# A change to a kernel

A Trainium2 kernel in raw Bass. Each change is traced through the code before it is run; then its result is given, and at the end why.

## The inputs

From the reference program:

~~~python
D_MODEL = 1024
BATCH = 1
SEQ = 512
DEPTH = 1
DEC_BATCH = 8
DEC_SEQ = 4
PAST_LEN = 1024
PAGE_SIZE = 128
D_A = D_MODEL // 2
G_A = 4
C_G = D_A // G_A
CHUNK = 128
HEAD_DIM = 64
H_G = 8
GROUPS = ((128, 1), (512, 4), (2048, 16))
N_GROUPS = 3
N_HEADS_B = H_G * N_GROUPS
D_QKV = N_HEADS_B * HEAD_DIM
D_B_OUT = H_G * HEAD_DIM
N_KEYS = 129
SUB_BLOCK = 128
ROT_DIM = HEAD_DIM // 4
ROPE_THETA = 500000.0
D_FF = 4 * D_MODEL
D_PLE = 256
D_IN = 2 * D_A + 3 * D_QKV + 2 * D_MODEL
EPS = 1e-6
NEG = -1e30
kernel_name = "gated_gmlp_dilated_attn_decoder_step"
_drawn_inputs = setup_inputs
def setup_inputs(seed: int = 0) -> dict:
    key = jax.random.key(seed)
    ks = jax.random.split(key, 32)
    f32 = jnp.float32
    def nrm(k, shape, scale=1.0):
        return jax.random.normal(k, shape, f32) * scale
    def gain(k, shape):
        return 1.0 + 0.05 * jax.random.normal(k, shape, f32)
    out = {
        "x_prompt": nrm(ks[0], (BATCH, SEQ, D_MODEL)),
        "x_sample": nrm(ks[1], (DEC_BATCH, DEC_SEQ, D_MODEL)),
        "p_prompt": nrm(ks[2], (DEPTH, BATCH, SEQ, D_PLE)),
        "p_sample": nrm(ks[3], (DEPTH, DEC_BATCH, DEC_SEQ, D_PLE)),
        "cache_kv_w128": nrm(ks[4], (DEPTH, DEC_BATCH, 2, min(GROUPS[0][0], PAST_LEN), H_G, HEAD_DIM)),
        "cache_kv_w512": nrm(ks[5], (DEPTH, DEC_BATCH, 2, min(GROUPS[1][0], PAST_LEN), H_G, HEAD_DIM)),
        "cache_kv_w2048": nrm(ks[6], (DEPTH, DEC_BATCH, 2, min(GROUPS[2][0], PAST_LEN), H_G, HEAD_DIM)),
        "g_mix": gain(ks[7], (DEPTH, D_MODEL)),
        "w_in": nrm(ks[8], (DEPTH, D_MODEL, D_IN), D_MODEL ** -0.5),
        "g_v": gain(ks[9], (DEPTH, D_A)),
        "w_s": nrm(ks[10], (DEPTH, G_A, CHUNK, CHUNK), CHUNK ** -0.5),
        "b_s": 1.0 + 0.1 * nrm(ks[11], (DEPTH, G_A, CHUNK)),
        "g_q": gain(ks[12], (DEPTH, HEAD_DIM)),
        "g_k": gain(ks[13], (DEPTH, HEAD_DIM)),
        "w_oa": nrm(ks[14], (DEPTH, D_A, D_MODEL), D_A ** -0.5),
        "w_ob": nrm(ks[15], (DEPTH, D_B_OUT, D_MODEL), D_B_OUT ** -0.5),
        "w_o": nrm(ks[16], (DEPTH, D_MODEL, D_MODEL), D_MODEL ** -0.5),
        "g_ffn": gain(ks[17], (DEPTH, D_MODEL)),
        "w_ff1": nrm(ks[18], (DEPTH, D_MODEL, D_FF), D_MODEL ** -0.5),
        "w_ff2": nrm(ks[19], (DEPTH, D_FF, D_MODEL), D_FF ** -0.5),
        "g_ple": gain(ks[20], (DEPTH, D_MODEL)),
        "w_ple_gate": nrm(ks[21], (DEPTH, D_MODEL, D_MODEL), D_MODEL ** -0.5),
        "w_ple_proj": nrm(ks[22], (DEPTH, D_PLE, D_MODEL), D_PLE ** -0.5),
    }
    return out
def setup_inputs(seed=0):
    import zlib
    import numpy as np
    out = dict(_drawn_inputs(seed))
    spreads = {}
    factors = {'g_q': 8.0, 'g_ple': 23.658}
    for name, (base, spread) in spreads.items():
        noise = np.random.default_rng([zlib.crc32(name.encode()), seed]).standard_normal(out[name].shape)
        drawn = base * np.exp(spread * noise) if base else spread * noise
        out[name] = __import__('jax').numpy.asarray(drawn.astype(out[name].dtype))
    for name, factor in factors.items():
        out[name] = (out[name] * factor).astype(out[name].dtype)
    return out
~~~

## The kernel

This version passes the check below. Parts that the changes do not touch are left out, as marked.

~~~python
import numpy as np
import concourse.bass as bass
from concourse import mybir
from contextlib import ExitStack
F32, F32R, BF16 = mybir.dt.float32, mybir.dt.float32r, mybir.dt.bfloat16
ALU, ACT, AX = mybir.AluOpType, mybir.ActivationFunctionType, mybir.AxisListType
D, SEQ, NB, T = 1024, 512, 8, 4
NS = NB * T
NT = SEQ + NS
HALF = NT // 2
H, HD, NG = 8, 64, 3
WIN = (128, 512, 1024)
QKV = H * NG * HD
DA, DPLE, DFF = 512, 256, 4096
KD = D // 128
HP = 2 * KD + 1
EPS, SCALE = 1e-6, HD ** -0.5
GELU_A, GELU_B = 0.044715, 0.7978845608028654
# ... lines 19 to 29 left out
UNITS = []
# ... lines 31 to 33 left out
U_FF = len(UNITS)
# ... lines 35 to 44 left out
GELU = [u for u in range(U_FF) if UNITS[u][1] in ("va", "u")]
def zc(u):
    return sum(STAGED[:u + 1]) + max(0, u + 1 - U_FF)
# ... lines 48 to 51 left out
def kqn(u):
    return sum(1 for x in UNITS[:u] if x[1] in ("k", "q"))
def stores_heads(u):
    _, kind, g, _, sub = UNITS[u]
    return sub == 2 or (kind == "k" and not (g == 0 and sub == 0))
PIECES = [(0, 2 * c + x, b) for c in range(H // 2) for b in range(2) for x in range(2)] + [(1, h, 0) for h in range(H)] + [(2, h, 0) for h in range(H)]
PIECE_SLOT = [18 + j for j in range(16)] + [36 + j for j in range(8)] + [54 + j for j in range(8)]
S_AT = {s: j for j, s in enumerate(PIECE_SLOT)}
def paired(j):
    return PIECES[j][0] < 2
# ... lines 62 to 65 left out
KEYS = (32, 32, 16)
CHUNKS = []
# ... lines 68 to 95 left out
TJOBS = {}
TINDEX = {}
def _plan_tjobs():
    n = 0
    order = []
    for s in range(SLOTS):
# ... lines 102 to 125 left out
        if s == 98:
            order.append((s, ("ps",)))
    order += [(SLOTS, ("y", m)) for m in range(KD)]
    for s, job in order:
        TJOBS.setdefault(s, []).append(job)
        TINDEX[job] = n
        n += 1
_plan_tjobs()
SJOBS = {}
SINDEX = {}
def _plan_sjobs():
# ... lines 137 to 144 stand in the diff
            n += 1
_plan_sjobs()
def small_steps(s):
    t, sc = TJOBS.get(s, []), [x for x in SJOBS.get(s, []) if not (paired(x[1]) and x[1] % 2)]
    steps = [("transposes", x) for x in t if x[0] == "qk"] + [("scores", x) for x in sc if x[0] == "piece"]
    steps += [("transposes", x) for x in t if x[0] != "qk"] + [("scores", x) for x in sc if x[0] != "piece"]
    if s - 2 in S_AT:
        steps.append(("values", S_AT[s - 2]))
    return steps
STEPS = {s: small_steps(s) for s in range(SLOTS)}
def build(nc, t):
    ctx = ExitStack()
    with ctx:
# ... lines 158 to 160 left out
        A_C = A_W + 2 * 4096 + 4 * 8192
# ... lines 162 to 164 left out
        A_O = A_V + KD * NT * 4
        OB = 4 * H * 66 * 4
        A_F = A_O + 3 * OB
# ... lines 168 to 171 left out
        def sb(name, shape, dt, at):
            size = int(np.prod(shape[1:])) * (2 if dt == BF16 else 4)
            ends[0] = max(ends[0], at + size)
            return nc.alloc_sbuf_tensor_at(name, shape, dt, offset=base + at)
# ... lines 176 to 181 left out
        sq = sb("sq", [128, 2, NT], F32, A_C + 2 * NT * 4)
# ... lines 183 to 187 left out
        va = sb("va", [128, 4, DA], F32, A_QK1)
# ... lines 189 to 198 left out
        O_blk = sb("O_blk", [128, 4, H, 66], F32, A_O)
        O2 = sb("O2", [128, 4, H, 66], F32, A_O)
        O0 = sb("O0", [128, 4, H, 66], F32, A_O + OB)
        O1 = sb("O1", [128, 4, H, 66], F32, A_O + 2 * OB)
# ... lines 203 to 211 left out
        fin = sb("fin", [128, 2, 512], F32, A_F)
        prob = sb("prob", [128, 2, 512], F32, A_F + 4096)
        PT = sb("PT", [128, 2, 512], F32, A_F + 8192)
        gx_b = sb("gx_b", [128, D], F32, A_O)
# ... lines 216 to 227 left out
        sc = sb("sc", [128, 33, H], F32, at); at += 33 * H * 4
        sm = sb("sm", [128, 8, H], F32, at); at += 8 * H * 4
        vn = sb("vn", [128, 512], F32, at); at += 2048
        vas = vn[NG * NS:128]
        Sn = sb("Sn", [NS, 256], F32, at); at += 1024
        A_K = at
# ... lines 234 to 236 left out
        ones = sb("ones", [128, 128], F32, A_K + 2304)
        cs = sb("cs", [128, 5, 2, 16], F32, A_K + 2816)
        gq_b = sb("gq_b", [128, HD], F32, A_K + 3456)
        gk_b = sb("gk_b", [128, HD], F32, A_K + 3712)
        gcol = sb("gcol", [128, 3, KD], F32, A_K + 3968)
        mhalf = sb("mhalf", [128, 32], F32, A_K + 4064)
        st = sb("st", [128, 2, 32], F32, A_K + 4192)
        al = sb("al", [128, NG, 32], F32, A_K + 4448)
        mx = sb("mx", [128, 32], F32, A_K + 4832)
        rot = sb("rot", [128, 8, 16], F32, A_K + 4960)
# ... lines 247 to 253 stand in the diff
        mt, mx8 = Sn[0:H, 0:128], Sn[0:H, 128:256]
        assert base + ends[0] <= nc.sbuf_usable_end, (base + ends[0], nc.sbuf_usable_end)
        def pb(name, shape):
# ... lines 257 to 260 left out
        psO = pb("psO", [128, 512])
        def sem(name):
            return ctx.enter_context(nc.semaphore(name))
# ... lines 264 to 272 stand in the diff
        vn_stored, v_residues = [sem(f"vn_stored{g}") for g in range(NG)], sem("v_residues")
        t_ready, t_out, s_ready, max_ready = sem("t_ready"), sem("t_out"), sem("s_ready"), sem("max_ready")
        mask_written = sem("mask_written")
        exp_done, pv_ready, o_out = sem("exp_done"), sem("pv_ready"), sem("o_out")
        o_moved = sem("o_moved")
        chunk_landed = [sem(f"chunk_landed{r}") for r in range(RING)]
        late_landed = [sem(f"late_landed{r}") for r in range(RING)]
        q_landed, keys_used, values_used = sem("q_landed"), sem("keys_used"), sem("values_used")
        cache_copied = sem("cache_copied")
        MERGED = {UNIT["ob", m]: m for m in range(KD)}
        smp_masked, smp_exp, smp_den = sem("smp_masked"), sem("smp_exp"), sem("smp_den")
        top_row, top_all, top_exp, den_all, acc_ready = sem("top_row"), sem("top_all"), sem("top_exp"), sem("den_all"), sem("acc_ready")
        va_sq, va_rstd, va_done, va_stored = sem("va_sq"), sem("va_rstd"), sem("va_done"), sem("va_stored")
        mix_done, ab_hi, ab_lo = sem("mix_done"), sem("ab_hi"), sem("ab_lo")
        al_arg, al_exp, o1_scaled, b_ready = sem("al_arg"), sem("al_exp"), sem("o1_scaled"), sem("b_ready")
        ws_done, ws_rows = sem("ws_done"), sem("ws_rows")
        ident_in, gx_in, x_tile_in = sem("ident_in"), sem("gx_in"), [sem(f"x_tile_in{a}") for a in range(5)]
# ... lines 290 to 319 left out
        def bc(ap, axis, n):
            v = ap.unsqueeze(axis)
            shape = list(v.shape)
            shape[axis] = n
            return v.broadcast_to(shape)
# ... lines 325 to 346 left out
        q_rows = nc.dram_tensor("q_rows", [NG, NS, 512], F32, kind="Internal").ap()
# ... lines 348 to 358 left out
        def s_bank(j):
            return gm[:, 3] if score_bank(j) else psS[:]
        def mask_of(j):
            g, _, pair = PIECES[j]
# ... lines 363 to 371 left out
        def _(sp):
# ... lines 373 to 475 left out
        def _(act):
            steps = [0]
            def link(ins):
                steps[0] += 1
                ins.then_inc(act_step, 1)
                act.wait_ge(act_step, steps[0])
# ... lines 482 to 487 left out
            def stage_slot(u):
                n = zc(u)
                if n > 2:
# ... lines 491 to 497 stand in the diff
                act.wait_ge(unit_ready, u + 1)
                if kind in NATURAL:
                    rows = 128 if sub < 2 else NS
                    n = 512 if sub < 2 else 256
                    src = gm[0:rows, u % 3, 0:n]
                else:
                    src = gm[:, 2 * (u % 2):2 * (u % 2) + 2, 0:HALF]
                def two(ap):
                    return ap.rearrange("p (n c) -> p n c", n=2)
                if kind in ("k", "q", "va"):
# ... lines 508 to 521 stand in the diff
                        if g == 2 and i == 0 and sub == 0:
                            act.wait_ge(v_stored[0], V_STORES[0])
                            act.wait_ge(pv_ready, 16)
                        nc.scalar.copy(V[g % 2][:, 2 * sub:2 * sub + 2, 4 * i:4 * i + 4, 0:HD],
# ... lines 526 to 537 stand in the diff
                    elif sub == 1:
                        dst = t["kvp0"][1, :, cols].rearrange("i (h d) -> i h d", h=4)
                        act.dma_start(dst, V[0][:, 3, 4 * i:4 * i + 4, 0:HD]).then_inc(v_stored[g], 16)
                elif kind in ("ga", "gb"):
                    if kind == "ga":
                        m = 2 * i + sub
                        if m == 0:
                            act.wait_ge(exp_done, 32)
                            act.wait_ge(pv_ready, 32)
                            act.wait_ge(va_sq, 5)
                        if m == 4:
                            act.wait_ge(z_used, zc(UNIT["oa", 3]))
# ... lines 550 to 556 left out
                    nc.scalar.activation(two(out), src, ACT.Tanh, scale=0.5).then_inc(unit_out, 1)
                elif kind == "pj":
                    if sub == 0:
                        act.wait_ge(h_lo_done, HP)
                    nc.scalar.copy(two(proj[:, sub]), src).then_inc(unit_out, 1)
                else:
                    r = stage_slot(u)
                    nc.scalar.copy(two(z[:, r]), src).then_inc(unit_out, 1)
                if kind == "wo":
                    m = 2 * i + sub
# ... lines 567 to 572 stand in the diff
            def square_x(m, n, zu):
                act.wait_ge(z_used, zu)
                if n >= 2:
                    act.wait_ge(ss_done, n - 1)
                nc.scalar.activation(sq[:, m % 2], xT[:, m], ACT.Square).then_inc(xsq, 1)
            def gained_hi(n, m, zu):
                act.wait_ge(z_used, zu)
                nc.scalar.activation(h_hi[:, m], xT[:, m], ACT.Copy, scale=gcol[:, n + 1, m:m + 1]).then_inc(h_hi_done, 1)
            def take_transposes(job):
                n = TINDEX[job]
# ... lines 583 to 585 left out
                if kind == "qk":
                    u = job[1]
                    _, qk, g, i, sub = UNITS[u]
                    dst = (qT if qk == "q" else kT)[g % 2][:, 2 * i:2 * i + 2, 256 * sub:256 * sub + 256]
                    if g == 2 and i == 0 and sub == 0:
                        act.wait_ge(s_ready, SINDEX[("piece", 15)] + 1)
                    if g:
                        dst = (qT if qk == "q" else kT)[g % 2][:, 2 * i:2 * i + 2].rearrange("p c (a n) -> p c a n", a=4)
# ... lines 594 to 597 left out
                    if qk == "k":
                        act.wait_ge(fin_ready, kqn(u) + 1)
                        f = fin[:, kqn(u) % 2]
                        cols = slice(256 * i, 256 * i + 256)
# ... lines 602 to 605 left out
                        else:
                            dst = t[f"kvp{g}"][0, :, cols].rearrange("(b p) f -> p b f", p=128)[:, 2 * sub:2 * sub + 2]
# ... lines 608 to 656 left out
            def take_output(j):
                g, hd, pair = PIECES[j]
                O = (O_blk, O1, O2)[g]
# ... lines 660 to 663 left out
                W = HD + 1
                if g:
                    dst, n = O[:, :, hd, 0:W], 4
                else:
                    dst, n = O[:, 2 * pair:2 * pair + 2, hd, 0:W], 2
                nc.scalar.copy(dst, psO[:, 0:W * n].rearrange("p (a d) -> p a d", d=W)).then_inc(o_out, 1)
            def store_sample_heads(u):
                _, qk, g, i, _ = UNITS[u]
                n = kqn(u)
                act.wait_ge(fin_ready, n + 1)
                cols = slice(256 * i, 256 * i + 256)
                dst = t[f"kvs{g}"][:, 0, WIN[g] - T:WIN[g], cols] if qk == "k" else q_rows[g, :, cols]
                act.dma_start(dst, fin[0:NS, n % 2, 0:256]).then_inc(fin_stored[n % 2], 16)
            def square_tile(a):
                rows = 128 if a < 4 else NS
                act.wait_ge(x_tile_in[a], 16)
                src = xn[:, a] if a < 4 else xs[:]
                nc.scalar.activation(junk[0:rows], src, ACT.Square, accum_out=st[0:rows, 0, a:a + 1]).then_inc(x_sq, 1)
                act.wait_ge(x_sq, a + 1)
            def tile_hi(a):
                for half in range(2):
# ... lines 685 to 692 stand in the diff
            split_hi(0, 0, None)
            tile_hi(1)
            square_tile(2)
# ... lines 696 to 704 left out
            for s in range(SLOTS):
                p, kind, g, i, sub = UNITS[s]
                if sub == 0:
# ... lines 708 to 723 stand in the diff
                    take_transposes(job)
                if s in KEYS_END:
# ... lines 726 to 745 stand in the diff
                        act.wait_ge(const_in, CONSTS)
                        mk = mask_of(NEXT_IN_BANK[j])
                        nc.scalar.copy(s_bank(j).rearrange("p (x y n) -> p x y n", x=mk.shape[1], n=128) if len(mk.shape) == 4 else
                                       s_bank(j).rearrange("p (x n) -> p x n", n=128), mk).then_inc(mask_written, 1)
                if s - 2 in S_AT:
                    take_output(S_AT[s - 2])
                if s == 62:
                    act.wait_ge(t_ready, TINDEX[("qk", UNIT["k", (2, 1, 1)])] + 1)
                    act.wait_ge(fin_stored[0], FIN_STORES[0])
                    act.wait_ge(fin_stored[1], FIN_STORES[1])
                    act.wait_ge(z_used, zc(59))
                    for a in range(5):
                        src = va[:, a] if a < 4 else vas
                        rows = slice(0, 128) if a < 4 else slice(NG * NS, 128)
                        nc.scalar.activation(fin[rows, 0], src, ACT.Square, accum_out=st[rows, 1, a:a + 1]).then_inc(va_sq, 1)
                        act.wait_ge(va_sq, a + 1)
                if s == 64:
                    act.wait_ge(va_done, 5)
                    act.dma_start(t["cvp"], va[:, 3]).then_inc(va_stored, 16)
# ... lines 765 to 771 stand in the diff
                    for g_ in range(4):
                        nc.scalar.copy(x2_hi[:, g_], uT[:, g_]).then_inc(ab_hi, 1)
            def take_y(m):
# ... lines 775 to 778 left out
                if m % 4 == 3:
                    cols = slice(128 * (m - 3), 128 * (m + 1))
                    act.wait_ge(y_nat, m + 1)
                    act.wait_ge(t_out, n + 1)
                    act.dma_start(t["y_prompt"].rearrange("(b p) d -> p b d", p=128)[:, :, cols], xn[:, :, cols]).then_inc(y_stored, 16)
                    act.dma_start(t["y_sample"][:, cols], xs[:, cols]).then_inc(y_stored, 16)
# ... lines 785 to 824 left out
        def _(pe):
# ... lines 826 to 1004 left out
            def scores(job):
                j = job[1]
                g, hd, pair = PIECES[j]
# ... lines 1008 to 1025 left out
                for at, qs, ks in blocks:
                    for jj in both:
                        hd = PIECES[jj][1]
                        rows, c = slice(64 * (hd % 2), 64 * (hd % 2) + 64), hd // 2
# ... lines 1030 to 1033 left out
            def values(j):
                g, hd, pair = PIECES[j]
# ... lines 1036 to 1042 left out
                W = HD + 1
# ... lines 1044 to 1065 left out
            def y_transposes(m):
                pe.wait_ge(z_used, zc(U_PG + m))
# ... lines 1068 to 1071 left out
                if m >= 1:
                    pe.wait_ge(y_nat, m)
                nc.tensor.transpose(psO[0:NS, 0:128], xT[:, m, SEQ:NT], ident[:]).then_inc(t_ready, 1)
            def busy(n):
# ... lines 1076 to 1086 stand in the diff
                        small_step(s - 1, n)
                unit(s)
                if s == UNIT["pj", 3]:
                    norm_sum(0)
                if s == UNIT["pj", 7]:
                    norm_spread(0)
            def hidden_group(j, final=False):
                for q in range(FF_PANELS):
# ... lines 1095 to 1097 left out
                    for sub in range(2):
                        uu = 2 * q + sub
                        u = j * FF_UNITS + (U_FF + uu)
                        pe.wait_ge(unit_out, u - 1)
# ... lines 1102 to 1125 left out
        def _(dve):
            steps = [0]
            vec = nc.vector
            def link(ins):
                steps[0] += 1
                ins.then_inc(dve_step, 1)
                dve.wait_ge(dve_step, steps[0])
            def split_lo(pp, r):
                for hh in range(2):
                    dve.wait_ge(w_hi_done, pp * 2 + (hh + 1))
                    cols = slice(hh * 1024, hh * 1024 + 1024)
                    vec.tensor_tensor(w_lo[:, r, cols], w_raw[:, hh], w_hi[:, r, cols].bitcast(F32),
                                      ALU.subtract).then_inc(w_lo_done, 1)
            def shape_kq(u):
                sub = UNITS[u][4]
                return (128, 2) if sub < 2 else (NS, 1)
            def sum_squares(u):
                rows, nt = shape_kq(u)
                r, n = (zc(u) - 1) % 2, kqn(u)
# ... lines 1145 to 1165 stand in the diff
                        dve.wait_ge(t_ready, TINDEX[("qk", prev)] + 1)
# ... lines 1167 to 1177 stand in the diff
                sn = bc(cs[0:rows, t0:t0 + nt, 1], 2, 4)
                a = rot[0:rows, 0:4 * nt].rearrange("p (t h) d -> p t h d", t=nt)
                b = rot2[0:rows, 0:4 * nt].rearrange("p (t h) d -> p t h d", t=nt)
# ... lines 1181 to 1187 stand in the diff
                dve.wait_ge(lo_rows, sum(x[1] in NATURAL and x[4] == 2 for x in UNITS[:u + 1]))
                if kind == "v":
                    dst, lo = vn[NS * g:NS * g + NS, 256 * i:256 * i + 256], Sn[0:NS]
                else:
                    dst, lo = z[0:NS, r, 0:256], sq[0:NS, r, 256:512]
                vec.tensor_tensor(dst, gm[0:NS, u % 3, 0:256], lo, ALU.add).then_inc(unit_out, 1)
            def gelu_shape(u):
                kind, sub = UNITS[u][1], UNITS[u][4]
                return (128, NT) if kind == "u" else (128, 512) if sub < 2 else (NS, 256)
            def gelu_inner(u):
# ... lines 1198 to 1206 stand in the diff
                r = (zc(u) - 1) % 2
                dve.wait_ge(gelu_tanh, GELU.index(u) + 1)
                if GELU.index(u) == 0:
                    dve.wait_ge(s_ready, SINDEX[("piece", 23)] + 1)
                if kind == "u":
                    dst, th, zz = uT[:, 2 * i + sub], sq[:, r], z[:, r]
                elif sub < 2:
                    dst = va[:, 2 * sub:2 * sub + 2, 256 * i:256 * i + 256]
                    th, zz = (x[:, r, 0:512].rearrange("p (t n) -> p t n", t=2) for x in (sq, z))
                else:
                    dst, th, zz = vn[NG * NS:128, 256 * i:256 * i + 256], sq[0:NS, r, 0:256], z[0:NS, r, 0:256]
                vec.scalar_tensor_tensor(out=dst, in0=th, scalar=1.0, in1=zz, op0=ALU.add, op1=ALU.mult).then_inc(z_used, 1)
            def take_scores(job):
                dve.wait_ge(s_ready, SINDEX[job] + 1)
                j = job[1]
                g, hd, pair = PIECES[j]
                O = (O_blk, O1, O2)[g]
# ... lines 1224 to 1237 stand in the diff
                _, g, j, nk = CHUNKS[n]
                c = kv[:, n % RING, 0:nk]
                dve.wait_ge(landed(n), chunk_count(n))
                dve.wait_ge(q_landed, 16 * T * (g + 1))
                link(vec.tensor_tensor(c, c, bc(Qb[:], 1, nk), ALU.mult))
                vec.tensor_reduce(sc[:, j:j + nk], heads(c), AX.X, ALU.add).then_inc(keys_used, 1)
            def mask_weights(g):
                n = KEYS[g] + 1
# ... lines 1246 to 1271 left out
            def take_values(n):
                _, g, j, nk = CHUNKS[n]
# ... lines 1274 to 1311 left out
            def scale_tile(a):
                rows = 128 if a < 4 else NS
# ... lines 1314 to 1323 left out
            dve.wait_ge(gx_in, 16)
# ... lines 1325 to 1335 left out
            v = psS[:, 0:KD * NS].rearrange("p (k n) -> p k n", k=KD)
            for x in range(2):
                link(vec.tensor_tensor(hs[x][:, :, NS:2 * NS], v[:, 4 * x:4 * x + 4], hs[x][:, :, 0:NS].bitcast(F32), ALU.subtract))
# ... lines 1339 to 1349 stand in the diff
                    dve.wait_ge(va_rstd, 1)
                    dve.wait_ge(const2_in, CONSTS2)
                    for a in range(4):
                        vec.scalar_tensor_tensor(out=va[:, a], in0=va[:, a], scalar=st[:, 1, a:a + 1], in1=gv_b[:],
                                                 op0=ALU.mult, op1=ALU.mult).then_inc(va_done, 1)
                    vec.scalar_tensor_tensor(out=vas, in0=vas, scalar=st[NG * NS:128, 1, 4:5], in1=gv_b[NG * NS:128],
                                             op0=ALU.mult, op1=ALU.mult).then_inc(va_done, 1)
# ... lines 1357 to 1366 stand in the diff
                if s == 65:
                    for gg in range(4):
                        dve.wait_ge(t_out, TINDEX[("mix", gg)] + 1)
                        v = sq[:, gg % 2, 0:SEQ].rearrange("p (c n) -> p c n", c=4)
                        link(vec.tensor_tensor(v, v, bc(bs_b[:, gg], 1, 4), ALU.add))
                        vec.scalar_tensor_tensor(out=uT[:, gg, 0:SEQ], in0=sq[:, gg % 2, 0:SEQ], scalar=0.5, in1=uT[:, gg, 0:SEQ],
                                                 op0=ALU.mult, op1=ALU.mult).then_inc(mix_done, 1)
                    dve.wait_ge(t_out, TINDEX[("mixs",)] + 1)
                    v = sq[:, 0, 0:4 * NS].rearrange("p (g b t) -> p g b t", g=4, b=NB)
                    link(vec.tensor_tensor(v, v, bc(bs_b[:, :, 0:T], 2, NB), ALU.add))
# ... lines 1377 to 1384 left out
                if s == 67:
                    dve.wait_ge(al_exp, 1)
                    dve.wait_ge(o_moved, 256)
                    W = HD + 1
# ... lines 1389 to 1414 left out
                if s == KEYS_END[2] + 5:
                    dve.wait_ge(top_exp, 1)
                    vec.tensor_tensor(sm[:, 2], sm[:, 2], sm[:, 5], ALU.mult).then_inc(den_all, 1)
                if s == VALUES_END + 1:
                    dve.wait_ge(t_out, TINDEX[("ds",)] + 1)
                    link(vec.reciprocal(sm[:, 6], sm[:, 6]))
                    link(vec.tensor_tensor(sm[:, 5], sm[:, 5], sm[:, 6], ALU.mult))
                    dve.wait_ge(values_used, kind_count(NCH - 1))
                    link(vec.tensor_tensor(acc[:, 0], acc[:, 0], acc[:, 1], ALU.add))
                    vec.tensor_tensor(acc[:, 0].rearrange("p (h d) -> p h d", d=HD), acc[:, 0].rearrange("p (h d) -> p h d", d=HD),
                                      bc(sm[:, 5], 2, HD), ALU.mult).then_inc(acc_ready, 1)
                if s == VALUES_END + 2:
                    dve.wait_ge(t_out, TINDEX[("sb",)] + 1)
                    vec.tensor_tensor(x2_lo[:, 4:8, SEQ:NT], sq[:, 0, 0:4 * NS].rearrange("p (c n) -> p c n", c=4),
                                      x2_hi[:, 4:8, SEQ:NT].bitcast(F32), ALU.subtract).then_inc(ab_lo, 1)
# ... lines 1430 to 1437 stand in the diff
                    if m == 0:
                        dve.wait_ge(ab_hi, 4)
                        dve.wait_ge(va_stored, 16 * 2)
                    dve.wait_ge(unit_out, s + 1)
                    vec.scalar_tensor_tensor(out=mA[:, m], in0=tha[:, m % 4], scalar=1.0, in1=z[:, r], op0=ALU.add,
                                             op1=ALU.mult).then_inc(z_used, 1)
                if s - 1 in MERGED:
                    m = MERGED[s - 1]
                    dve.wait_ge(h_hi_done, 2 * KD + m + 1)
                    vec.scalar_tensor_tensor(out=h_lo[:, m], in0=mA[:, m], scalar=0.5, in1=h_hi[:, m].bitcast(F32), op0=ALU.mult,
                                             op1=ALU.subtract).then_inc(h_lo_done, 1)
                if kind == "ob":
                    m, r = 4 * i + sub, (zc(s) - 1) % 2
                    dve.wait_ge(unit_out, s + 1)
# ... lines 1452 to 1460 left out
                if s in (97, 98):
# ... lines 1462 to 1464 left out
                    vec.tensor_tensor(pT_lo[:, k, 0:SEQ], sqf[:, k, 0:SEQ], pT_hi[:, k, 0:SEQ].bitcast(F32), ALU.subtract).then_inc(h_lo_done, 1)
                if s == 99:
                    dve.wait_ge(t_out, TINDEX[("ps",)] + 1)
                    dve.wait_ge(h_hi_done, 3 * KD + 3)
                    vec.tensor_tensor(pT_lo[:, :, SEQ:NT], sqf[:, 0, 0:2 * NS].rearrange("p (k n) -> p k n", k=2),
                                      pT_hi[:, :, SEQ:NT].bitcast(F32), ALU.subtract).then_inc(h_lo_done, 1)
                if kind == "pj":
                    if sub == 5:
                        norm_mean(0)
                    if sub == 6:
                        norm_diagonals(0)
# ... lines 1476 to 1481 stand in the diff
                for n in CH_AT.get(s, []):
                    (take_keys if CHUNKS[n][0] == "keys" else take_values)(n)
                if s in KEYS_END:
                    mask_weights(KEYS_END.index(s))
            norm_rows(0)
            def hidden_group(j, final=False):
                for q in range(FF_PANELS):
                    split_lo(j * FF_PANELS + (P_FF + q + 1), (P_FF + q + 1) % 2)
                    for sub in range(2):
# ... lines 1491 to 1493 left out
                        if q < 4:
                            dve.wait_ge(unit_out, u + 1)
# ... lines 1496 to 1531 left out
        def _(pool):
            steps = [0]
            gp = nc.gpsimd
            def link(ins):
                steps[0] += 1
                ins.then_inc(pool_step, 1)
                pool.wait_ge(pool_step, steps[0])
            def inverse_root(ap):
                return gp.tensor_tensor(ap, ap, mhalf[0:ap.shape[0], 0:ap.shape[1]], ALU.pow)
            link(gp.memset(mhalf[:], -0.5))
            link(gp.memset(ones[:], 1.0))
            link(gp.memset(V[0][:, :, :, HD:HD + 1], 1.0))
            gp.memset(V[1][:, :, :, HD:HD + 1], 1.0).then_inc(zeroed, 1)
            for a in range(5):
                pool.wait_ge(x_sq, a + 1)
                v = st[0:128 if a < 4 else NS, 0, a:a + 1]
# ... lines 1548 to 1553 stand in the diff
                src = t["cache2f"][bass.ds(pair, 1), T * 512 + part * n:T * 512 + (part + 1) * n].rearrange("o (x y) -> (o x) y", x=64)
                dst = t["kvs2f"][bass.ds(pair, 1), part * n:(part + 1) * n].rearrange("o (x y) -> (o x) y", x=64)
                pool.dma_start(dst, src).then_inc(cache_copied, 16)
            def load_chunk(n):
# ... lines 1558 to 1561 left out
                if nk == 1 and kind == "values":
                    pool.wait_ge(vn_stored[g], 16 * 2)
                for dst, src in chunk_loads(n):
                    pool.dma_start(dst, src).then_inc(late_landed[n % RING], 16)
            def copy_states(g, pair, part, parts):
                n = (WIN[g] - T) * 512 // parts
                src = t[f"cache{g}f"][bass.ds(pair, 1), T * 512 + part * n:T * 512 + (part + 1) * n].rearrange("o (x y) -> (o x) y", x=64)
                dst = t[f"kvs{g}f"][bass.ds(pair, 1), part * n:(part + 1) * n].rearrange("o (x y) -> (o x) y", x=64)
                pool.dma_start(dst, src).then_inc(cache_copied, 16)
            def add_square(m, n):
                pool.wait_ge(xsq, n + 1)
                if m == 0:
# ... lines 1574 to 1576 left out
                    gp.tensor_copy(ss[:], sq[:, 0]).then_inc(ss_done, 1)
                else:
                    pool.wait_ge(ss_done, n)
                    gp.tensor_tensor(ss[:], ss[:], sq[:, m % 2], ALU.add).then_inc(ss_done, 1)
            def norm_inverse(n):
                pool.wait_ge(n_ms, n + 1)
                link(inverse_root(st[:, 0, 16:20]))
# ... lines 1584 to 1589 stand in the diff
                    pool.wait_ge(ssq_ready, n + 1)
                    v = st[0:rows, 1, 16 + 8 * (n % 2):16 + 8 * (n % 2) + 4 * nt]
                    link(gp.tensor_scalar(v, v, 1.0 / HD, EPS, ALU.mult, ALU.add))
                    inverse_root(v).then_inc(rstd_ready, 1)
# ... lines 1594 to 1599 left out
                if s == 52:
                    pool.wait_ge(const2_in, CONSTS2)
                    pool.wait_ge(fin_ready, 36)
                    gp.tensor_tensor(ws_tril[:], ws_nat[:], bc(tril[:], 1, 4), ALU.mult).then_inc(ws_done, 1)
# ... lines 1604 to 1639 left out
def constants():
# ... lines 1641 to 1644 left out
    before = np.where(k >= q, zero, no)
# ... lines 1646 to 1663 left out
    for a in range(5):
        rows = np.arange(128 if a < 4 else NS)
# ... lines 1666 to 1714 left out
~~~

## The check

Each version is built for the chip and then run in the instruction-level simulator with its race detector on. The run must end, and the outputs must be finite and agree with the reference within bounds. A version can fail by a data race, a semaphore race, a deadlock, NaN or inf, wrong values, a read of memory that it has not written, or a refusal by the build. The simulator fills memory that was never written with NaN and refuses most reads of bytes that still belong to an earlier tile. The race detector takes semaphore waits and drains, with what follows from them, as order. Queue order serves between TensorE's matmuls and transposes, except in the row-tile case below; on another engine it does not order a compute instruction's write after an earlier compute instruction's read, whatever the distance. It also counts as data races, when nothing orders them, two engines on one PSUM bank and 32-partition quadrant, reads included; two matmuls from different row tiles of one tiling mode into one bank and quadrant; and two Pool instructions in which different Q7 cores both read or both write the same 16 partitions, the cores being counted from each operand's start partition. A wait on an engine's compute instruction covers its earlier compute instructions. Most reads of SBUF or PSUM bytes last written under another tensor's name are refused, padding included.

## Change 1, to the kernel above

~~~diff
--- before.py
+++ after.py
@@ -137,8 +137,10 @@
     n = 0
     for s in range(SLOTS):
         jobs = []
-        if s in S_AT:
+        if s in S_AT and not (paired(S_AT[s]) and S_AT[s] % 2):
             jobs.append(("piece", S_AT[s]))
+            if paired(S_AT[s]):
+                jobs.append(("piece", S_AT[s] + 1))
         for job in jobs:
             SJOBS.setdefault(s, []).append(job)
             SINDEX[job] = n
@@ -247,7 +249,6 @@
         rot2 = sb("rot2", [128, 8, 16], F32, A_K + 5472)
         tril = sb("tril", [128, 128], F32, A_K + 5984)
         same_b = sb("same_b", [128, NS], F32, A_K + 6496)[NG * NS:128]
-        ngm = sb("ngm", [128, 2, 4], F32, A_K + 7424)
         kmask = sb("kmask", [128, 8], F32, A_K + 6624)
         fold = sb("fold", [128, 160], F32, A_K + 6656)
         mm = sb("mm", [8, NS], F32, A_K + 7296)
@@ -264,9 +265,10 @@
         w_landed = [sem("w_landed0"), sem("w_landed1")]
         w_hi_done, w_lo_done = sem("w_hi_done"), sem("w_lo_done")
         unit_ready, unit_out, z_used = sem("unit_ready"), sem("unit_out"), sem("z_used")
+        gain_scaled = sem("gain_scaled")
         sq_ready, ssq_ready, rstd_ready = sem("sq_ready"), sem("ssq_ready"), sem("rstd_ready")
         lo_rows = sem("lo_rows")
-        fin_ready, sq_taken = sem("fin_ready"), sem("sq_taken")
+        fin_ready = sem("fin_ready")
         fin_stored = [sem("fin_stored0"), sem("fin_stored1")]
         gelu_arg, gelu_tanh = sem("gelu_arg"), sem("gelu_tanh")
         v_stored = [sem(f"v_stored{g}") for g in range(NG)]
@@ -491,7 +493,7 @@
                     act.wait_ge(z_used, n - 2)
                     prev = [x for x in range(u) if zc(x) == n - 2 and STAGED[x]][0]
                     if UNITS[prev][1] in ("k", "q"):
-                        act.wait_ge(sq_taken, kqn(prev) + 1)
+                        act.wait_ge(ssq_ready, kqn(prev) + 1)
                 return (n - 1) % 2
             def evacuate(u):
                 p, kind, g, i, sub = UNITS[u]
@@ -508,14 +510,13 @@
                     r = stage_slot(u)
                     if sub == 2:
                         nc.scalar.copy(sq[0:NS, r, 256:512], gm[NS:2 * NS, u % 3, 0:256]).then_inc(lo_rows, 1)
-                        act.wait_ge(unit_out, u + 1)
-                        nc.scalar.activation(sq[0:NS, r, 0:256], z[0:NS, r, 0:256], ACT.Square).then_inc(sq_ready, 1)
                     else:
-                        nc.scalar.activation(sq[:, r, 0:n], src, ACT.Square).then_inc(sq_ready, 1)
+                        nc.scalar.activation(sq[:, r, 0:n], src, ACT.Square,
+                                             scale=GELU_A ** 0.5 if kind == "va" else 1.0).then_inc(sq_ready, 1)
                         nc.scalar.copy(z[:, r, 0:n], src).then_inc(unit_out, 1)
                 elif kind == "u":
                     r = stage_slot(u)
-                    nc.scalar.activation(two(sq[:, r]), src, ACT.Square).then_inc(sq_ready, 1)
+                    nc.scalar.activation(two(sq[:, r]), src, ACT.Square, scale=GELU_A ** 0.5).then_inc(sq_ready, 1)
                     nc.scalar.copy(two(z[:, r]), src).then_inc(unit_out, 1)
                 elif kind == "v":
                     if sub < 2:
@@ -526,12 +527,10 @@
                                        src.rearrange("p (t h d) -> p t h d", t=2, h=4)).then_inc(unit_out, 1)
                     else:
                         nc.scalar.copy(Sn[0:NS], gm[NS:2 * NS, u % 3, 0:256]).then_inc(lo_rows, 1)
-                    act.wait_ge(unit_out, u + 1)
+                    if sub < 2:
+                        act.wait_ge(unit_out, u + 1)
                     cols = slice(256 * i, 256 * i + 256)
-                    if sub == 2:
-                        dst = t[f"kvs{g}"][:, 1, WIN[g] - T:WIN[g], cols]
-                        act.dma_start(dst, vn[NS * g:NS * g + NS, cols]).then_inc(vn_stored[g], 16)
-                    elif g > 0:
+                    if sub < 2 and g > 0:
                         for x in range(2 * sub, 2 * sub + 2):
                             dst = t[f"kvp{g}"][1, 128 * x:128 * x + 128, cols].rearrange("p (h d) -> p h d", h=4)
                             act.dma_start(dst, V[g % 2][:, x, 4 * i:4 * i + 4, 0:HD]).then_inc(v_stored[g], 16)
@@ -567,6 +566,17 @@
                     if m == 0:
                         act.wait_ge(ab_lo, 9)
                     square_x(m, m, zc(u))
+            def gelu_tanh_of(u):
+                _, kind, _, _, sub = UNITS[u]
+                act.wait_ge(gelu_arg, GELU.index(u) + 1)
+                r = (zc(u) - 1) % 2
+                rows, n = (128, NT) if kind == "u" else (128, 512) if sub < 2 else (NS, 256)
+                nc.scalar.activation(sq[0:rows, r, 0:n], sq[0:rows, r, 0:n], ACT.Tanh, scale=GELU_B).then_inc(gelu_tanh, 1)
+            def square_samples(u):
+                r = (zc(u) - 1) % 2
+                act.wait_ge(unit_out, u + 1)
+                nc.scalar.activation(sq[0:NS, r, 0:256], z[0:NS, r, 0:256], ACT.Square,
+                                     scale=GELU_A ** 0.5 if UNITS[u][1] == "va" else 1.0).then_inc(sq_ready, 1)
             def merged_hi(m):
                 act.wait_ge(z_used, zc(UNIT["ob", m]))
                 nc.scalar.mul(h_hi[:, m], mA[:, m], 0.5).then_inc(h_hi_done, 1)
@@ -685,8 +695,8 @@
                     act.wait_ge(xt_ready, 2 * a + half + 1)
                     nc.scalar.copy(h_hi[:, 4 * half:4 * half + 4, 128 * a:128 * a + 128],
                                    x_bank(a, half).rearrange("p (k n) -> p k n", k=4)).then_inc(h_hi_done, 1)
+            act.dma_start(gx_b[:], t["g_mix"].partition_broadcast(128)).then_inc(gx_in, 16)
             act.dma_start(ident[:], t["c_ident"]).then_inc(ident_in, 16)
-            act.dma_start(gx_b[:], t["g_mix"].partition_broadcast(128)).then_inc(gx_in, 16)
             square_tile(0)
             square_tile(1)
             tile_hi(0)
@@ -708,16 +718,17 @@
                     split_hi(p + 1, (p + 1) % 2, panel_end(p - 1) if p >= 1 else None)
                 if s - 1 in MERGED:
                     merged_hi(MERGED[s - 1])
+                if s >= 1 and UNITS[s - 1][4] == 2 and UNITS[s - 1][1] in ("k", "q", "va"):
+                    square_samples(s - 1)
+                if s >= 1 and UNITS[s - 1][1] in ("va", "u"):
+                    gelu_tanh_of(s - 1)
+                if s >= 1 and UNITS[s - 1][4] == 2 and UNITS[s - 1][1] == "v":
+                    act.wait_ge(unit_out, s)
                 evacuate(s)
                 if kind == "pj":
                     if sub == 0:
                         act.wait_ge(unit_ready, UNIT["wo", 7] + 1)
                     gained_hi(0, sub, zc(UNIT["wo", sub]))
-                if kind in ("va", "u"):
-                    act.wait_ge(gelu_arg, GELU.index(s) + 1)
-                    r = (zc(s) - 1) % 2
-                    rows, n = (128, NT) if kind == "u" else (128, 512) if sub < 2 else (NS, 256)
-                    nc.scalar.activation(sq[0:rows, r, 0:n], sq[0:rows, r, 0:n], ACT.Tanh, scale=GELU_B).then_inc(gelu_tanh, 1)
                 if s >= 2 and UNITS[s - 2][1] in ("k", "q") and UNITS[s - 2][4] == 2:
                     store_sample_heads(s - 2)
                 for job in TJOBS.get(s, []):
@@ -726,20 +737,22 @@
                     g_ = KEYS_END.index(s)
                     act.wait_ge(smp_masked, g_ + 1)
                     if g_:
-                        nc.scalar.activation(sm[:, 4], sm[:, 4], ACT.Exp, scale=SCALE)
-                    nc.scalar.activation(sc[:, 0:KEYS[g_] + 1], sc[:, 0:KEYS[g_] + 1], ACT.Exp, scale=SCALE).then_inc(smp_exp, 1)
+                        nc.scalar.activation(sm[:, 4], sm[:, 4], ACT.Exp)
+                    nc.scalar.activation(sc[:, 0:KEYS[g_] + 1], sc[:, 0:KEYS[g_] + 1], ACT.Exp).then_inc(smp_exp, 1)
                 if s == KEYS_END[2] + 4:
                     act.wait_ge(top_all, 1)
-                    nc.scalar.activation(sm[:, 5], sm[:, 5], ACT.Exp, scale=SCALE).then_inc(top_exp, 1)
-                if s in S_AT:
-                    j = S_AT[s]
+                    nc.scalar.activation(sm[:, 5], sm[:, 5], ACT.Exp).then_inc(top_exp, 1)
+                for job in SJOBS.get(s, []):
+                    j = job[1]
+                    g_, hd, pair = PIECES[j]
+                    O = (O_blk, O1, O2)[g_]
                     act.wait_ge(max_ready, j + 1)
                     if j >= 2:
                         act.wait_ge(t_ready, TINDEX[("pt", j - 2)] + 1)
                     w = 128 if PIECES[j][0] else 256
                     for x in range(512 // w):
-                        e = nc.scalar.activation(prob[:, j % 2, w * x:w * x + w], s_bank(j)[:, w * x:w * x + w], ACT.Exp, scale=SCALE,
-                                                 bias=ngm[:, j % 2, x:x + 1])
+                        e = nc.scalar.activation(prob[:, j % 2, w * x:w * x + w], s_bank(j)[:, w * x:w * x + w], ACT.Exp,
+                                                 bias=O[:, x if g_ else 2 * pair + x, hd, 65:66])
                     e.then_inc(exp_done, 1)
                     act.wait_ge(exp_done, j + 1)
                     if NEXT_IN_BANK[j] is not None:
@@ -765,7 +778,7 @@
                     act.dma_start(t["cvs"], vas).then_inc(va_stored, 16)
                 if s == 64:
                     act.wait_ge(al_arg, 1)
-                    nc.scalar.activation(al[:], al[:], ACT.Exp, scale=SCALE).then_inc(al_exp, 1)
+                    nc.scalar.activation(al[:], al[:], ACT.Exp).then_inc(al_exp, 1)
                 if s == 65:
                     act.wait_ge(mix_done, 5)
                     act.wait_ge(s_ready, SINDEX[("piece", 31)] + 1)
@@ -1076,11 +1089,11 @@
                 for _ in range(n):
                     nc.tensor.matmul(gm[:, 3, 0:128], ones[:], ones[:], start=True, stop=True)
             pe.wait_ge(zeroed, 1)
-            busy(40)
+            busy(22)
             pe.wait_ge(ident_in, 16)
             x_transposes(0)
             x_transposes(1)
-            busy(14)
+            busy(8)
             for s in range(SLOTS):
                 if s == UNIT["wo", 0]:
                     for n in range(len(STEPS[s - 1])):
@@ -1145,21 +1158,14 @@
                 dve.wait_ge(sq_ready, sq_count(u))
                 vec.tensor_reduce(st[0:rows, 1, 16 + 8 * (n % 2):16 + 8 * (n % 2) + 4 * nt],
                                   sq[0:rows, r, 0:256 * nt].rearrange("p (h d) -> p h d", d=HD), AX.X, ALU.add).then_inc(ssq_ready, 1)
-            def scale_heads(u):
+            def rotate_heads(u):
+                _, qk, g, i, sub = UNITS[u]
                 rows, nt = shape_kq(u)
                 r, n = (zc(u) - 1) % 2, kqn(u)
-                dve.wait_ge(unit_out, u + 1)
-                dve.wait_ge(rstd_ready, n + 1)
-                vec.tensor_tensor(sq[0:rows, r, 0:256 * nt].rearrange("p (h d) -> p h d", d=HD),
-                                  z[0:rows, r, 0:256 * nt].rearrange("p (h d) -> p h d", d=HD),
-                                  bc(st[0:rows, 1, 16 + 8 * (n % 2):16 + 8 * (n % 2) + 4 * nt], 2, HD), ALU.mult).then_inc(z_used, 1)
-            def finish_heads(u):
-                _, qk, g, i, sub = UNITS[u]
-                rows, nt = shape_kq(u)
-                n = kqn(u)
-                dve.wait_ge(z_used, zc(u))
                 if n == 0:
                     dve.wait_ge(const_in, CONSTS)
+                    dve.wait_ge(gain_scaled, 1)
+                dve.wait_ge(unit_out, u + 1)
                 if n >= 2:
                     prev = [x for x in range(u) if UNITS[x][1] in ("k", "q") and kqn(x) == n - 2][0]
                     if UNITS[prev][4] < 2:
@@ -1167,11 +1173,10 @@
                     if fin_count(n - 2):
                         dve.wait_ge(fin_stored[n % 2], fin_count(n - 2))
                 f = fin[0:rows, n % 2, 0:256 * nt]
-                r = (zc(u) - 1) % 2
                 gain = (gq_b if qk == "q" else gk_b)[0:rows]
-                vec.tensor_tensor(f.rearrange("p (h d) -> p h d", d=HD), sq[0:rows, r, 0:256 * nt].rearrange("p (h d) -> p h d", d=HD),
-                                  bc(gain, 1, 4 * nt), ALU.mult).then_inc(sq_taken, 1)
-                dve.wait_ge(sq_taken, n + 1)
+                vec.tensor_tensor(f.rearrange("p (h d) -> p h d", d=HD), z[0:rows, r, 0:256 * nt].rearrange("p (h d) -> p h d", d=HD),
+                                  bc(gain, 1, 4 * nt), ALU.mult).then_inc(z_used, 1)
+                dve.wait_ge(z_used, zc(u))
                 fv = f.rearrange("p (t h d) -> p t h d", t=nt, h=4)
                 t0 = 2 * sub if sub < 2 else 4
                 cos = bc(cs[0:rows, t0:t0 + nt, 0], 2, 4)
@@ -1181,7 +1186,13 @@
                 vec.tensor_tensor(a, fv[:, :, :, 0:16], cos, ALU.mult)
                 vec.tensor_tensor(b[:, :, :, 0:8], fv[:, :, :, 8:16], sn[:, :, :, 0:8], ALU.mult)
                 link(vec.tensor_tensor(b[:, :, :, 8:16], fv[:, :, :, 0:8], sn[:, :, :, 8:16], ALU.mult))
-                vec.tensor_tensor(fv[:, :, :, 0:16], a, b, ALU.add).then_inc(fin_ready, 1)
+                link(vec.tensor_tensor(fv[:, :, :, 0:16], a, b, ALU.add))
+            def scale_heads(u):
+                rows, nt = shape_kq(u)
+                n = kqn(u)
+                dve.wait_ge(rstd_ready, n + 1)
+                f = fin[0:rows, n % 2, 0:256 * nt].rearrange("p (h d) -> p h d", d=HD)
+                vec.tensor_tensor(f, f, bc(st[0:rows, 1, 16 + 8 * (n % 2):16 + 8 * (n % 2) + 4 * nt], 2, HD), ALU.mult).then_inc(fin_ready, 1)
             def join_samples(u):
                 _, kind, g, i, sub = UNITS[u]
                 r = (zc(u) - 1) % 2
@@ -1198,9 +1209,9 @@
                 rows, n = gelu_shape(u)
                 r = (zc(u) - 1) % 2
                 dve.wait_ge(sq_ready, sq_count(u))
-                link(vec.tensor_scalar(sq[0:rows, r, 0:n], sq[0:rows, r, 0:n], GELU_A, 1.0, ALU.mult, ALU.add))
                 dve.wait_ge(unit_out, u + 1)
-                vec.tensor_tensor(sq[0:rows, r, 0:n], sq[0:rows, r, 0:n], z[0:rows, r, 0:n], ALU.mult).then_inc(gelu_arg, 1)
+                vec.scalar_tensor_tensor(out=sq[0:rows, r, 0:n], in0=sq[0:rows, r, 0:n], scalar=1.0, in1=z[0:rows, r, 0:n],
+                                         op0=ALU.add, op1=ALU.mult).then_inc(gelu_arg, 1)
             def gelu_outer(u):
                 _, kind, g, i, sub = UNITS[u]
                 rows, n = gelu_shape(u)
@@ -1224,14 +1235,11 @@
                 if j == 24:
                     dve.wait_ge(o_moved, 256)
                     dve.wait_ge(t_ready, TINDEX[("ws",)] + 1)
-                if j >= 2:
-                    dve.wait_ge(exp_done, j - 1)
                 if g:
-                    m, sv, w = O[:, :, hd, 65], s_bank(j).rearrange("p (a n) -> p a n", a=4), 128
+                    m, sv = O[:, :, hd, 65], s_bank(j).rearrange("p (a n) -> p a n", a=4)
                 else:
-                    m, sv, w = O[:, 2 * pair:2 * pair + 2, hd, 65], s_bank(j).rearrange("p (a n) -> p a n", a=2), 256
-                link(vec.tensor_reduce(m, sv, AX.X, ALU.max))
-                vec.tensor_scalar(ngm[:, j % 2, 0:512 // w], m, -SCALE, None, ALU.mult).then_inc(max_ready, 1)
+                    m, sv = O[:, 2 * pair:2 * pair + 2, hd, 65], s_bank(j).rearrange("p (a n) -> p a n", a=2)
+                vec.tensor_reduce(m, sv, AX.X, ALU.max, negate=True).then_inc(max_ready, 1)
             def heads(ap):
                 return ap.rearrange("p x (h d) -> p x h d", d=HD)
             def take_keys(n):
@@ -1339,11 +1347,16 @@
             vec.tensor_tensor(h_lo[:, :, SEQ:NT], v, h_hi[:, :, SEQ:NT].bitcast(F32), ALU.subtract).then_inc(h_lo_done, 1)
             for s in range(SLOTS):
                 p, kind, g, i, sub = UNITS[s]
+                tail = s >= 1 and UNITS[s - 1][1] in ("k", "q") and UNITS[s - 1][4] == 2
+                tail_gelu = s >= 1 and UNITS[s - 1][1] == "va" and UNITS[s - 1][4] == 2
+                if tail:
+                    sum_squares(s - 1)
                 if sub == 0:
                     split_lo(p + 1, (p + 1) % 2)
-                if s >= 1 and UNITS[s - 1][1] in ("k", "q"):
+                if tail:
                     scale_heads(s - 1)
-                    finish_heads(s - 1)
+                if tail_gelu:
+                    gelu_inner(s - 1)
                 if s >= 1 and UNITS[s - 1][1] in ("va", "u"):
                     gelu_outer(s - 1)
                 if s == 63:
@@ -1357,10 +1370,10 @@
                 if s == 64:
                     dve.wait_ge(o_out, 32)
                     m0, m1, m2 = (flat(O)[:, :, 65] for O in (O0, O1, O2))
-                    link(vec.tensor_tensor(mx[:], m0, m1, ALU.max))
-                    link(vec.tensor_tensor(mx[:], mx[:], m2, ALU.max))
+                    link(vec.tensor_tensor(mx[:], m0, m1, ALU.min))
+                    link(vec.tensor_tensor(mx[:], mx[:], m2, ALU.min))
                     for gg, m in enumerate((m0, m1, m2)):
-                        last = vec.tensor_tensor(al[:, gg], m, mx[:], ALU.subtract)
+                        last = vec.tensor_tensor(al[:, gg], mx[:], m, ALU.subtract)
                         if gg < 2:
                             link(last)
                     last.then_inc(al_arg, 1)
@@ -1430,8 +1443,10 @@
                 if kind in NATURAL and sub == 2:
                     join_samples(s)
                 if kind in ("k", "q"):
-                    sum_squares(s)
-                if kind in ("va", "u"):
+                    if sub < 2:
+                        sum_squares(s)
+                    rotate_heads(s)
+                if kind == "u" or kind == "va" and sub < 2:
                     gelu_inner(s)
                 if kind == "oa":
                     m, r = 4 * i + sub, (zc(s) - 1) % 2
@@ -1476,6 +1491,8 @@
                     gained_lo(0, sub)
                 for job in SJOBS.get(s, []):
                     take_scores(job)
+                if kind in ("k", "q") and sub < 2:
+                    scale_heads(s)
                 for g_ in range(NG):
                     if s == KEYS_END[g_] + 1:
                         sum_weights(g_)
@@ -1548,6 +1565,7 @@
                 link(gp.tensor_scalar(v, v, 1.0 / D, EPS, ALU.mult, ALU.add))
                 inverse_root(v).then_inc(x_rstd, 1)
             pool.wait_ge(const_in, CONSTS)
+            gp.tensor_scalar(gq_b[:], gq_b[:], SCALE, None, ALU.mult).then_inc(gain_scaled, 1)
             def copy_window(x):
                 n = (WIN[2] - T) * 512 // 4
                 pair, part = (x // 4, x % 4) if isinstance(x, int) else x
@@ -1584,6 +1602,12 @@
                 inverse_root(st[0:NS, 0, 20:21]).then_inc(n_pow, 1)
             for s in range(SLOTS):
                 p, kind, g, i, sub = UNITS[s]
+                if s >= 1 and UNITS[s - 1][1] == "v" and UNITS[s - 1][4] == 2:
+                    _, _, vg, vi, _ = UNITS[s - 1]
+                    pool.wait_ge(unit_out, s)
+                    cols = slice(256 * vi, 256 * vi + 256)
+                    pool.dma_start(t[f"kvs{vg}"][:, 1, WIN[vg] - T:WIN[vg], cols],
+                                   vn[NS * vg:NS * vg + NS, cols]).then_inc(vn_stored[vg], 16)
                 if kind in ("k", "q"):
                     rows, nt = (128, 2) if sub < 2 else (NS, 1)
                     n = kqn(s)
~~~

### Trace

1. The diff in order.
- `_plan_sjobs`: pieces 2c and 2c+1 of a pair now share the even slot (`SJOBS`, `SINDEX`).
- `ngm` goes; `gain_scaled` comes; `sq_taken` goes.
- `stage_slot` waits on `ssq_ready`.
- `evacuate`: the sample square and the `unit_out` wait leave; squares of va/u take `scale=GELU_A ** 0.5`; the v sample store leaves.
- New ACT helpers `gelu_tanh_of`, `square_samples`, run one slot later.
- The `gx_b` and `ident` loads swap.
- ACT exponentials lose `scale=SCALE`; the bias is now `O[..., 65:66]`; the loop is over `SJOBS`.
- PE `busy` counts go 40 to 22 and 14 to 8.
- DVE: rotation comes before the rstd multiply, the gelu argument is one instruction, `take_scores` is one negated reduce, min replaces max at 64, and the slot order changes.
- Pool scales `gq_b` and issues the v sample stores.

2. Piece numbering. Old slots gave piece 0 at 18, 1 at 19, and so on. Now slot 18 holds 0 and 1, slot 20 holds 2 and 3, slot 32 holds 14 and 15, slot 36 holds 16 and 17, slot 42 holds 22 and 23, and 54 to 61 hold one each. `SINDEX` stays equal to j in both versions. `small_steps` still drops odd paired jobs through `not (paired(x[1]) and x[1] % 2)`, so PE computes each pair once. Closed.

3. Can ACT at slot 20 hang on piece 3? It waits `max_ready` 4 and `t_ready` for `("pt", 1)`. DVE slot 20 runs `take_scores` for 2 and 3 without waiting for an exponential. The `pt` slot is in left-out lines. `values` of piece 1 stands in `STEPS[21]`, after the transposes of that slot, so `("pt", 1)` fits slot 20 or 21. In slot 20 PE does scores 2/3, then pt 1, which needs exp 1, finished at slot 18. In slot 21 PE would be in unit 22, whose natural bank needs only unit 19 evacuated. Neither closes a loop on the printed lines.

4. Removed `dve.wait_ge(exp_done, j - 1)`. It protected `ngm[:, j % 2]`. Its replacement is column 65 of O, unique to (head, block) within each O tensor. `take_output` writes `0:W` with W = 65, columns 0 to 64, so column 65 survives. O2 shares bytes with O_blk; at j = 24 DVE waits `o_moved` 256, beyond the copies of O_blk, which follow the outputs and hence the exponentials. O_blk over `gx_b` (4096 of 8448 bytes) is separated from the DVE reads by many DVE waits. The bias slice is [128, 1], written under the same name before `max_ready`. Closed.

5. Values of the maxima. Stored m is now −max, so exp(s + m) is the shifted exponential. At slot 64, mx is the minimum of the negated maxima, −M, and `mx - m` = max − M ≤ 0. The sign agrees. This takes `negate=True` to negate the result of the reduce, the deliberate reading; the Trainium skill does not say.

6. SCALE. Pool multiplies `gq_b` by SCALE after `const_in`; DVE waits `gain_scaled` before its first read. Prompt q and `q_rows` both pass through `gq_b`, k through `gq_b` never. All displayed exponentials drop SCALE: prob, `sc`, `sm[:, 4]`, `sm[:, 5]`, `al`. Masks grow relative to scores, harmlessly. Each head's rotation is linear and rstd is constant over the head, so rotating first is equal up to rounding.

7. DVE order for a k triple, n, n+1, n+2. Slot s: sum(n), rotate(n), scale(n). Slot s+1: the same for n+1. Slot s+2: join, rotate(n+2). Slot s+3: sum(n+2), `split_lo`, scale(n+2). The `ssq_ready` and `fin_ready` increments stay in n order. sum(n+2) overwrites the `st` half read by scale(n); the `link` in rotate(n+1) lies between and covers it. sum(n+3) overwrites the half of n+1; the links of rotate(n+2) cover it. `rot` is protected by the new `link` on the final add, which also orders scale's in-place read of `fin`. Closed.

8. Fin reuse comes a slot earlier: can rotate(u) hang? For prev a tail at u−2, it waits `fin_stored` from `store_sample_heads(u - 2)`, which ACT issues at slot u after `evacuate(u)`. Evacuate needs `z_used` n−2 and `ssq_ready` of an older unit, both produced before. For prev a prompt unit, its transpose stands first in `STEPS`, and its ACT store precedes the score jobs. No cycle on printed lines; the exact qk slots are left out.

9. Staging buffers. The tail's rotate raises `z_used` before ACT's `square_samples` reads z at the next slot. Does a later write overtake? Reuse waits `ssq_ready` of that unit, which follows `sq_ready`, hence the square. `sq` is no longer read by the gain multiply, so `ssq_ready` suffices. For va, `z_used` comes only from `gelu_outer`, after tanh. Closed.

10. `unit_out` order. For a tail u, DVE's join takes it to u+1. ACT at slot u+1 waits u+1 in `square_samples`, or in `act.wait_ge(unit_out, s)` for v, before `evacuate(u+1)` can increment. Join itself follows `lo_rows` from ACT. Each value has one possible source. The same wait frees `Sn` for ACT's next copy.

11. Tail square and gelu handshakes. ACT slot s: `split_hi`, square, tanh, evacuate. DVE slot s for k/q: sum waits for the square, then `split_lo` waits for `w_hi_done`, already issued by ACT before the square. For va: `split_lo`, inner, outer; ACT does square, then tanh. No inversion. `sq_ready` keeps unit order. The argument is (A z² + 1) z and tanh is scaled by B: the same formula.

12. Pool. At slot s it waits `unit_out` s, which means unit s−1 is joined, then stores `vn` rows of partitions 32g. Only the queue changes, and the shapes are those ACT used. The later `vn_stored[g]` wait of 32 is on Pool too, so both stores must precede that `load_chunk` in program order; its slot is left out, and values chunks come late. Scale(s) now needs Pool's slot s inverse root within DVE slot s. A Pool load in slot s−1 that waited for chunk use in DVE slot s would hang; those slots are left out and nothing printed shows it.

13. PSUM banks. ACT exponentiates j and writes the next mask in its bank while DVE reduces j+1. The paired scores use the `gm[:, 3]`/`psS` choice of `score_bank`, whose body is left out. `s_ready`, `max_ready`, `exp_done` and `mask_written` order DVE, ACT and PE within each bank. The reduce's output is SBUF and its one tensor input is PSUM, which the Trainium skill's PSUM page allows VectorE.

14. The rest. `busy` matmuls write values nobody consumes, and `x_transposes` follow the `ident_in` wait. The swapped loads have separate semaphores. `s == 52` waits `fin_ready` 36, now raised after the last scale, later than every rotation.

15. No fault follows from the printed lines. The riskiest new access is ACT's late `z` read in `square_samples`, closed by `act.wait_ge(ssq_ready, kqn(prev) + 1)`. The remaining doubt is a hang through Pool's unseen chunk slots. The forecast is a pass.

Verdict before the run: it passes the check (chance of passing: 80 in 100).

### Result

The version passed the check.

## Why change 1 passed

A near version failed with a semaphore race:

~~~text
SemaphoreRace: Pool (I-12115) waits for semaphore $105 unit_out >= 15, which can be met by Activation (I-1027) (incremented it to 13), Activation (I-1034) (incremented it to 14), DVE (I-10250) (incremented it to 15) and also by Activation (I-1027) (incremented it to 13), Activation (I-1034) (incremented it to 14), Activation (I-1047) (incremented it to 16): on hardware the wait may pass after either.
~~~

From that version to this one:

~~~diff
--- before.py
+++ after.py
@@ -723,4 +723,6 @@
                 if s >= 1 and UNITS[s - 1][1] in ("va", "u"):
                     gelu_tanh_of(s - 1)
+                if s >= 1 and UNITS[s - 1][4] == 2 and UNITS[s - 1][1] == "v":
+                    act.wait_ge(unit_out, s)
                 evacuate(s)
                 if kind == "pj":
~~~

The place most easily broken is the new Pool wait `pool.wait_ge(unit_out, s)` ahead of the moved v sample store. For a v tail at unit s−1, DVE's `join_samples` supplies the increment that takes `unit_out` to s. ACT supplies the evacuation increments around it. With the old wait removed for `sub == 2`, nothing in `evacuate` of a v tail holds ACT until that join. ACT could then evacuate unit s and raise `unit_out` in place of DVE's increment.

The near version shows this. Pool waits for `unit_out` >= 15, which DVE I-10250 can meet after ACT's 13 and 14, but which ACT's I-1047 could meet as well. Pool might then store `vn` rows that the join had not written.

The differing lines are `if s >= 1 and UNITS[s - 1][4] == 2 and UNITS[s - 1][1] == "v":` and `act.wait_ge(unit_out, s)`, placed just before `evacuate(s)`. They make ACT's next increment follow DVE's, so each value has one source. For k, q and va tails, `square_samples(s - 1)` does this through `act.wait_ge(unit_out, u + 1)`. In the kernel before the change, `act.wait_ge(unit_out, u + 1)` in the v branch did it. The deciding rule, one possible set of increments per wait, comes from the message.

On a chip. No chip run of this version is shown, and a pass in the simulator leaves that open.

The trace in hindsight. The forecast was right. Step 10 decided it: it named the wait `act.wait_ge(unit_out, s)` before `evacuate(u+1)` and concluded that each value has one source. Step 15 nevertheless ranked the late `z` read in `square_samples` as the riskiest access; the near run shows that the `unit_out` order was the tighter place. Steps 3, 8, 12 and 13 rested on left-out lines: the `pt` and qk slots, Pool's chunk slots and `score_bank`. Step 5 took `negate=True` to negate the result, a guess. The pass settles these doubts for the simulator only.

To carry over. When a wait is removed from an engine that shares a counting semaphore with another engine, check that its next increment still follows the other's, or follows the wait that counts the other's, because a third engine's wait on that count may otherwise be met by the wrong one.
